# A change to a kernel

A Trainium2 kernel in raw Bass. Each change is traced through the code before it is run; then its result is given, and at the end why.

## The inputs

From the reference program:

~~~python
D_MODEL = 1024
BATCH = 1
SEQ = 512
DEPTH = 2
DEC_BATCH = 8
DEC_SEQ = 4
PAST_LEN = 2048
PAGE_SIZE = 128
D_MIX = D_MODEL
H_A = 4
DK_A = 128
DV_A = 128
CONV_W = 4
DELTA_CHUNK = 64
H_B = 4
HD_B = 64
DILATED = ((128, 1), (512, 4), (2048, 16))
MAX_WINDOW = 2048
WIN_STEPS = 128
BLK = 128
H_C = 4
DC = 32
DV_C = 2 * DC
NUM_BUCKETS = 32
REL_MAX_DIST = 2048
H_BIAS = H_B + H_C
D_FF = 2816
EPS = 1e-6
A_QK = H_A * DK_A
A_V = H_A * DV_A
A_CONV_CH = 2 * A_QK + A_V
A_Z = A_V
B_W = H_B * HD_B
C_QK = H_C * 2 * DC
C_V = H_C * DV_C
PROJ_SPLITS = (A_CONV_CH, A_CONV_CH + A_Z, A_CONV_CH + A_Z + H_A, A_CONV_CH + A_Z + 2 * H_A,
               A_CONV_CH + A_Z + 2 * H_A + 3 * B_W)
D_IN = PROJ_SPLITS[-1] + 2 * C_QK + C_V
kernel_name = 'hybrid_delta_dilated_diff_decoder_step'
~~~

The reference program's inputs, by name, type and shape:

~~~text
x_prompt: float32 [1, 512, 1024]
x_sample: float32 [8, 4, 1024]
state_delta: float32 [2, 8, 4, 128, 128]
state_conv: float32 [2, 8, 3, 1536]
cache_win_k: float32 [2, 8, 2048, 4, 64]
cache_win_v: float32 [2, 8, 2048, 4, 64]
cache_k: float32 [2, 160, 128, 4, 64]
cache_v: float32 [2, 160, 128, 4, 64]
page_table: int32 [8, 16]
w_in: float32 [2, 1024, 3592]
conv_w: float32 [2, 4, 1536]
a_log: float32 [2, 4]
dt_bias: float32 [2, 4]
a_norm_w: float32 [2, 128]
lambda_q1: float32 [2, 32]
lambda_k1: float32 [2, 32]
lambda_q2: float32 [2, 32]
lambda_k2: float32 [2, 32]
c_norm_w: float32 [2, 64]
rel_bias: float32 [32, 8]
w_out: float32 [2, 1024, 1024]
norm_ffn1: float32 [2, 1024]
w1_gate: float32 [2, 1024, 2816]
w1_up: float32 [2, 1024, 2816]
w1_down: float32 [2, 2816, 1024]
norm_mix: float32 [2, 1024]
norm_ffn2: float32 [2, 1024]
w2_gate: float32 [2, 1024, 2816]
w2_up: float32 [2, 1024, 2816]
w2_down: float32 [2, 2816, 1024]
final_norm: float32 [1024]
~~~

## The kernel

This version passes the check below. Parts that the changes do not touch are left out, as marked.

~~~python
from contextlib import ExitStack
import numpy as np
import concourse.bass as bass
from concourse import mybir
F32 = mybir.dt.float32
I32 = mybir.dt.int32
U32 = mybir.dt.uint32
ACT = mybir.ActivationFunctionType
ALU = mybir.AluOpType
AX = mybir.AxisListType.X
ds = bass.ds
D, DEPTH, FF, EPS = 1024, 2, 2816, 1e-6
SEQ, NB_S, T_S = 512, 8, 4
NS = NB_S * T_S
NT = SEQ + NS
HALF = NT // 2
KD = D // 128
NF = FF // 128
NH, DK, CONV_CH, CONV_W = 4, 128, 1536, 4
D_IN = 3592
BA_COL, BC_COL = 2048, 2056
NZ = 28
PAST, PAGE, PAGES, POOL_PAGES = 2048, 128, 16, 160
U_TAB = 2304
U_MAX = PAST + T_S - 1
NEG = -1.0e30
RING = 4
KEYS_B = 896
LV = 26
def columns():
    at, where = 0, {}
    for name, n in (("ident", 128), ("ones", 128), ("tri", 128), ("neg", 128), ("blk64", 128), ("flip", 128),
                    ("lm", 7 * 128), ("tri4", 32), ("neg4", 32), ("blk4", 32), ("bsel", 8), ("comb", 64),
                    ("offc", 16), ("offb", 8), ("m0", 1), ("m1", 1), ("eps", 1), ("one", 1), ("lam0", 2), ("oml", 2), ("p32", 1)):
        where[name] = (at, at + n)
        at += n
    return where, at
def constant_arrays():
    where, n = columns()
    c = np.zeros((128, n), np.float32)
    def put(name, a):
        lo, hi = where[name]
        c[:a.shape[0], lo:hi] = a.reshape(a.shape[0], -1)
# ... lines 44 to 76 left out
    put("lam0", np.tile(lam0, (128, 1)))
    put("oml", np.tile(1.0 - lam0, (128, 1)))
# ... lines 79 to 94 left out
SIGNALS = (
# ... lines 96 to 111 left out
def trunk(nc, A, O, scratch):
    where, n_const = columns()
    with ExitStack() as ctx:
        def sb(name, *shape, dt=F32):
            return ctx.enter_context(nc.sbuf_tensor(name, [128, *shape], dt))
        xT = sb("residual", KD, NT)
        hT = sb("normed_or_mixed", KD, NT)
# ... lines 119 to 140 left out
        ps = ctx.enter_context(nc.psum_tensor("banks", [128, 8, 512], F32))
        flat = ps[:, :, :].rearrange("p b n -> p (b n)")
        def C(name, rows=128):
            lo, hi = where[name]
            return con[0:rows, lo:hi]
        def carve(tensor, start, *shape):
            n = int(np.prod(shape))
            v = tensor[:, start:start + n]
            if len(shape) == 2:
                v = v.rearrange("p (a b) -> p a b", a=shape[0])
            if len(shape) == 3:
                v = v.rearrange("p (a b c) -> p a b c", a=shape[0], b=shape[1])
            return v, start + n
        hidden, _ = carve(work, 0, NF, NT)
        gated, _ = carve(work, NF * NT, 2, NT)
# ... lines 156 to 158 left out
        table, t_end = carve(work, e_end, U_TAB)
        strip_raw, s_end = carve(work, 0, 8, SEQ)
        win_b, _ = carve(work, s_end + 1100, U_MAX + 1)
        win_c, _ = carve(work, t_end, U_MAX + 1)
# ... lines 163 to 237 left out
        def qc_of(b, pair):
            return qc_all[:, 256 * b + 128 * pair:256 * b + 128 * pair + 128]
        def qb_of(b, pair):
            return qb_all[:, 256 * b + 128 * pair:256 * b + 128 * pair + 128]
        def maps(u):
            return 1 if u < 16 else 2
        def qk_of(u, mp):
            head = u // 4 % 4
            if u < 16:
                return 16 + head // 2, 18 + head // 2, 64 * (head % 2), 64
            return 22 + head // 2, 24 + head // 2, 64 * (head % 2) + 32 * mp, 32
# ... lines 249 to 254 left out
        for n in SIGNALS:
            s[n] = ctx.enter_context(nc.semaphore(n))
        block = ctx.enter_context(nc.Block())
        def alone(eng):
            eng.sem_inc(s["passed"], 1)
        def window_block(blk):
            return (128 * blk, 128) if blk < 4 else (512 + 96 * (blk - 4), 96)
        def half(bank, h):
            return ps[:, bank + h, 0:HALF]
        def both(bank):
            return ps[:, bank:bank + 2, 0:HALF]
        def tok(v):
            return v.rearrange("p (h n) -> p h n", h=2)
        def over(v, n):
            return v.unsqueeze(2).broadcast_to([v.shape[0], v.shape[1], n])
        def per_head(v, n=4):
            return v.unsqueeze(1).broadcast_to([v.shape[0], n, v.shape[1]])
        @block.sync
        def _(sp):
            def ld(dst, src, name, inc=16):
                return sp.dma_start(dst, src).then_inc(s[name], inc)
            ld(con[:, :], A["consts"], "in_const")
            ld(x_rows[:, 0:4, :], A["x_prompt"][0].rearrange("(t p) d -> p t d", p=128), "in_x")
            ld(x_rows[0:NS, 4, :], A["x_sample"].rearrange("b t d -> (b t) d"), "in_x")
            ld(vec_rows_a[0:96, :], A["conv_w"].rearrange("l j (c p) -> (l j c) p", p=128), "in_vec")
            for l in range(DEPTH):
                for i, name in enumerate(("norm_ffn1", "norm_mix", "norm_ffn2")):
                    ld(vec_rows_b[LV * l + 8 * i:LV * l + 8 * i + 8, :],
                       A[name][l].rearrange("(k p) -> k p", p=128), "in_vec")
                ld(vec_rows_b[LV * l + 24:LV * l + 25, :], A["a_norm_w"][l:l + 1], "in_vec")
                for h in range(2):
                    ld(vec_rows_b[LV * l + 25:LV * l + 26, 64 * h:64 * h + 64], A["c_norm_w"][l:l + 1], "in_vec")
            ld(vec_rows_b[2 * LV:2 * LV + 8, :], A["final_norm"].rearrange("(k p) -> k p", p=128), "in_vec")
            ld(relb[0:32, :], A["rel_bias"], "in_bias")
            ld(relb[32:34, :], A["pick"], "in_bias")
            ld(bucket_rows[0:34, :], A["buckets"], "in_bias")
            for i, name in enumerate(("lambda_q1", "lambda_k1", "lambda_q2", "lambda_k2")):
                ld(lam_rows[:, i, :], A[name].rearrange("l d -> (l d)").partition_broadcast(128), "in_lam")
            ld(a_log_c, A["a_log"].rearrange("l h -> (l h)").partition_broadcast(128), "in_lam")
            ld(dt_c, A["dt_bias"].rearrange("l h -> (l h)").partition_broadcast(128), "in_lam")
            for l in range(DEPTH):
                ld(all_ba[:, l], A["w_in"][l, :, BA_COL:BC_COL].rearrange("(k p) n -> p k n", p=128), "in_lam")
            for pg in range(4):
                src = bass.AP(tensor=A["page_table"].tensor, offset=pg, ap=[[0, 32], [4, 32]])
                sp.dma_start(page_of[32 * pg:32 * pg + 32, :], src, allow_slow_non_contiguous=True).then_inc(s["in_pages"], 16)
            sp.wait_ge(s["setup_ev"], 11)
            ld(scratch[:, :], table[0:8, :], "table_out")
            sp.wait_ge(s["table_out"], 16)
            for h in range(8):
                src = bass.AP(tensor=scratch.tensor, offset=h * U_TAB + U_MAX - 384 - 127, ap=[[1, 128], [1, SEQ]])
                ld(strip_raw[:, h, :], src, "in_strip")
            for step in range(T_S):
                off = T_S - 1 - step
                for b in range(4):
                    ld(win_c[32 * b + step:32 * b + 32:4, 0:PAST + T_S],
                       bass.AP(tensor=scratch.tensor, offset=4 * U_TAB + off, ap=[[U_TAB, 4], [0, 2], [1, PAST + T_S]]),
                       "in_rows")
                ld(win_b[step:128:4, 0:PAST + T_S],
                   bass.AP(tensor=scratch.tensor, offset=off, ap=[[0, 8], [U_TAB, 4], [1, PAST + T_S]]), "in_rows")
            def load_gate(l, w, f, slot):
                for i, name in enumerate((f"w{w + 1}_gate", f"w{w + 1}_up")):
                    dst = wslot[:, slot, 1024 * i:1024 * i + 1024].rearrange("p (k n) -> p k n", k=KD)
                    src = A[name][ds(l, 1), :, ds(f * 128, 128)].rearrange("l (k p) n -> p (l k) n", p=128)
                    ld(dst, src, f"w_loaded{slot}")
            def load_down(l, w, o, slot):
                dst = wslot[:, slot, 0:11 * 128].rearrange("p (k n) -> p k n", k=11)
                src = A[f"w{w + 1}_down"][ds(l, 1), slot * 1408:slot * 1408 + 1408, ds(o * 128, 128)]
                ld(dst, src.rearrange("l (k p) n -> p (l k) n", p=128), f"w_loaded{slot}", 32)
            def load_wide(l, name, col, slot):
                dst = wslot[:, slot, :].rearrange("p (k n) -> p k n", k=KD)
                src = A[name][ds(l, 1), :, ds(col, 256)].rearrange("l (k p) n -> p (l k) n", p=128)
                ld(dst, src, f"w_loaded{slot}", 32)
            def ffn_loads(l, w):
                it = l * 2 + w
                for slot in range(2):
                    if w == 0:
                        sp.wait_ge(s["down_half" if slot == 0 else "down_done"], it * 8 + 1)
                    else:
                        sp.wait_ge(s["out_done"], l * 8 + 6 + 2 * slot)
                    load_gate(l, w, slot, slot)
                with sp.Fori(1, 11) as j:
                    for slot in range(2):
                        sp.wait_ge(s["gu_done"], it * 22 + j * 2 + slot - 1)
                        load_gate(l, w, j * 2 + slot, slot)
                for slot in range(2):
                    sp.wait_ge(s["gu_done"], it * 22 + 21 + slot)
                    load_down(l, w, 0, slot)
                with sp.Fori(1, 8) as o:
                    for slot in range(2):
                        sp.wait_ge(s["down_half" if slot == 0 else "down_done"], it * 8 + o + 1)
                        load_down(l, w, o, slot)
            with sp.Fori(0, DEPTH) as l:
                sp.wait_ge(s["x_new"], l * 3 + 1)
                ld(conv_in[0:24, :], A["state_conv"][ds(l, 1)].rearrange("l b j c -> (l b j) c"), "conv_in")
                ffn_loads(l, 0)
                for slot in range(2):
                    sp.wait_ge(s["down_half" if slot == 0 else "down_done"], l * 16 + 8 + 1)
                    load_wide(l, "w_in", slot * 256, slot)
                with sp.Fori(1, 4) as j:
                    for slot in range(2):
                        sp.wait_ge(s["proj_done"], l * 28 + 4 * j + 2 * slot - 2)
                        load_wide(l, "w_in", j * 512 + slot * 256, slot)
                with sp.Fori(4, 7) as j:
                    for slot in range(2):
                        sp.wait_ge(s["proj_done"], l * 28 + 4 * j + 2 * slot - 2)
                        load_wide(l, "w_in", j * 512 + slot * 256 + 8, slot)
                for slot in range(2):
                    sp.wait_ge(s["proj_done"], l * 28 + 26 + 2 * slot)
                    load_wide(l, "w_out", slot * 256, slot)
                sp.wait_ge(s["state_done"], l * 5 + 5)
                for h in range(NH):
                    ld(t["st"][:, h], A["state_delta"][ds(l, 1), :, h].rearrange("l b k v -> k (l b) v"), "st_in")
                def load_window(name, dst, n, slot, sem):
                    rows = A[name][ds(l, 1), ds(n, 1)].rearrange("l b p h d -> (l b p) (h d)")
                    ld(dst[:, slot, 0:4, :], rows[1536:2048].rearrange("(p r) c -> p r c", r=4), sem)
                    ld(dst[0:96, slot, 4:8, :], rows[0:1536].rearrange("(a r) c -> a r c", r=16)[:, 0:4, :], sem)
                sp.wait_ge(s["ck_free"], l * 32 + 32 + 4)
                for slot in range(2):
                    load_window("cache_win_k", b_rows, slot, slot, f"bk_in{slot}")
                sp.wait_ge(s["cv_free"], l * 32 + 32 + 4)
                for slot in range(2):
                    load_window("cache_win_v", bv_rows, slot, slot, f"bv_in{slot}")
                for name, dst, tag in (("cache_win_k", b_rows, "bk"), ("cache_win_v", bv_rows, "bv")):
                    with sp.Fori(1, 4) as j:
                        for slot in range(2):
                            sp.wait_ge(s[tag + "_free"], l * 8 + j * 2 + slot + 1)
                            alone(sp)
                            load_window(name, dst, j * 2 + slot, slot, f"{tag}_in{slot}")
                for slot in range(2):
                    sp.wait_ge(s["out_done"], l * 8 + 2 + 2 * slot)
                    load_wide(l, "w_out", 512 + slot * 256, slot)
                ffn_loads(l, 1)
        @block.gpsimd
        def _(gp):
            def st(dst, src, name):
                return gp.dma_start(dst, src).then_inc(s[name], 16)
            with gp.Fori(0, DEPTH) as l:
                gp.wait_ge(s["rows_a"], l * 5 + 5)
# ... lines 393 to 405 left out
                def load_chunk(name, n):
                    tag, dst = ("ck", c_rows) if name == "cache_k" else ("cv", cv_rows)
                    gp.wait_ge(s[tag + "_free"], l * 32 + n + 1)
                    alone(gp)
                    rows = A[name].rearrange("l n (k r) h d -> (l n k) (r h d)", r=4)
                    gp.indirect_dma_start(dst[:, n % RING].rearrange("p r c -> p (r c)"), None, rows,
                                          bass.IndirectOffsetOnAxis(ap=lay_rows[:, n:n + 1], axis=0))\
                        .then_inc(s[f"{tag}_in{n % RING}"], 16)
                gp.wait_ge(s["layer_vecs"], l + 1)
                for n in range(0, 12):
                    load_chunk("cache_k", n)
# ... lines 417 to 439 left out
        def _(pe):
# ... lines 441 to 447 left out
            def turn(out, in_, rows=128):
                return pe.transpose(out, in_, ident[0:rows, 0:rows])
            pe.wait_ge(s["in_const"], 16)
            pe.wait_ge(s["in_x"], 32)
            for i in range(1, 6):
                if i > 2:
                    pe.wait_ge(s["setup_ev"], i - 2)
                bank = 2 * (i % 2)
                n = 128 if i < 5 else NS
# ... lines 457 to 459 left out
                mm.then_inc(s["setup_mm"], 1)
            pe.wait_ge(s["setup_ev"], 4)
            pe.wait_ge(s["in_vec"], 16 * (1 + DEPTH * 6 + 1))
            turn(ps[:, 0, 0:96], vec_rows_a[0:96, :], 96)
            turn(ps[:, 0, 96:156], vec_rows_b[0:60, :], 60).then_inc(s["setup_mm"], 1)
            pe.wait_ge(s["in_bias"], 48)
            for c in range(5):
                i, n = 7 + c, min(512, U_TAB - 512 * c)
                pe.wait_ge(s["setup_ev"], i - 2)
                pe.matmul(ps[0:8, 2 * (i % 2), 0:n], relb[0:34, :], bucket_rows[0:34, 512 * c:512 * c + n],
                          start=True, stop=True).then_inc(s["setup_mm"], 1)
            pe.wait_ge(s["in_strip"], 128)
            for h in range(8):
                i = 12 + h
                pe.wait_ge(s["setup_ev"], i - 2)
                pe.matmul(ps[:, 2 * (i % 2), :], C("flip"), strip_raw[:, h, :],
                          start=True, stop=True).then_inc(s["setup_mm"], 1)
            def norm(n):
                pe.wait_ge(s["sq_added"], n * 8 + 9)
                for h in range(2):
                    mm = pe.matmul(half(0, h), C("ones"), gated[:, 0, h * HALF:(h + 1) * HALF], start=True, stop=True)
                mm.then_inc(s["ssq_done"], 1)
            def ffn(l, w):
                it = l * 2 + w
                fill = l * 47 + 28 * w
                def gate_up(j, slot):
                    pe.wait_ge(s[f"w_loaded{slot}"], (fill + j + 1) * 32)
                    pe.wait_ge(s["gu_free"], it * 22 + j * 2 + slot + 1)
                    for i in range(2):
                        for k in range(KD):
                            if isinstance(j, int) and slot == 0 and i == 0:
                                pe.wait_ge(s["h_done"], (l * 3 + 2 * w) * 8 + k + 1)
                            at = 1024 * i + 128 * k
                            for h in range(2):
                                mm = pe.matmul(half(4 * slot + 2 * i, h), wslot[:, slot, at:at + 128],
                                               hT[:, k, h * HALF:(h + 1) * HALF], start=k == 0, stop=k == KD - 1)
                    mm.then_inc(s["gu_done"], 1)
                for slot in range(2):
                    gate_up(0, slot)
                with pe.Fori(1, 11) as j:
                    for slot in range(2):
                        gate_up(j, slot)
                pe.wait_ge(s["gu_free"], it * 22 + 22 + 2)
                alone(pe)
                with pe.Fori(0, 4) as j:
                    for u in range(2):
                        pe.wait_ge(s["down_free"], it * 8 + j * 2 + u + 1)
                        for part in range(2):
                            pe.wait_ge(s[f"w_loaded{part}"], (fill + 11 + j * 2 + u + 1) * 32)
                            for q in range(11):
                                for h in range(2):
                                    mm = pe.matmul(half(4 * u, h), wslot[:, part, 128 * q:128 * q + 128],
                                                   hidden[:, 11 * part + q, h * HALF:(h + 1) * HALF],
                                                   start=part == 0 and q == 0, stop=part == 1 and q == 10)
                            mm.then_inc(s["down_done" if part else "down_half"], 1)
            def square_sums(base, u, ones, sqb, bank=0):
                pe.wait_ge(s["gsq"], base + u + 1)
                pe.wait_ge(s["gsqrt"], base + u + 1)
                for h in range(2):
                    mm = pe.matmul(half(bank + 2 * u, h), ones, sqb[:, u, h * HALF:(h + 1) * HALF],
                                   start=True, stop=True)
                mm.then_inc(s["gmm"], 1)
            def project(l):
                def fill(j, slot, bank, back):
                    pe.wait_ge(s[f"w_loaded{slot}"], (l * 47 + 19 + j + 1) * 32)
                    for u in range(2):
                        pe.wait_ge(s["proj_v" if u else "proj_a"], l * 14 + j * 2 + slot + 3 - back)
                        for k in range(KD):
                            if isinstance(j, int) and slot == 0 and u == 0:
                                pe.wait_ge(s["h_done"], (l * 3 + 1) * 8 + k + 1)
                            at = 256 * k + 128 * u
                            for h in range(2):
                                mm = pe.matmul(half(bank + 2 * u, h), wslot[:, slot, at:at + 128],
                                               hT[:, k, h * HALF:(h + 1) * HALF], start=k == 0, stop=k == KD - 1)
                        mm.then_inc(s["proj_done"], 1)
# ... lines 535 to 699 left out
            def group_c(l, g):
                G = l * 2 + g
                pe.wait_ge(s["cq"], G + 1)
                def scores(n):
                    pe.wait_ge(s["kt_a"], G * 16 + n + 1)
                    pe.wait_ge(s["kt_v"], G * 16 + n + 1)
                    for pair in range(2):
                        mm = pe.matmul(ps[:, n % 4, :], qc_of(n // 4, pair), c_kt[:, n % 2, pair, :],
                                       start=n < 4 and pair == 0, stop=n >= 12 and pair == 1)
                    mm.then_inc(s["cs_mm"], 1)
# ... lines 710 to 728 left out
                for blk in range(16):
                    pe.matmul(ps[:, blk // 8, 64 * (blk % 8):64 * (blk % 8) + 64], c_s[:, 128 * blk:128 * blk + 128],
                              comb[:, :], start=True, stop=True)
                pe.matmul(ps[0:NS, 2, 0:64], c_s[:, PAST:PAST + NS], comb[:, :], start=True, stop=True).then_inc(s["cpt_mm"], 1)
                pe.wait_ge(s["cpt_sb"], G + 1)
                for n in range(16):
# ... lines 735 to 751 left out
            def sample_b(l):
                pe.wait_ge(s["bq"], l + 1)
                def scores(b):
                    pe.wait_ge(s["bkt_a"], l * 8 + b + 1)
                    pe.wait_ge(s["bkt_v"], l * 8 + b + 1)
                    for pair in range(2):
                        for i, n in ((0, 512), (1, 384)):
                            mm = pe.matmul(ps[:, i, 0:n], qb_of(b, pair), b_kt[:, b % 2, pair, 512 * i:512 * i + n],
                                           start=b == 0 and pair == 0, stop=b == 7 and pair == 1)
                    mm.then_inc(s["bs_mm"], 1)
# ... lines 762 to 775 left out
                for b in range(NB_S):
                    for pair in range(2):
                        mm = pe.matmul(ps[:, 2, 0:NS], qb_of(b, pair), z[:, 18 + pair, SEQ:NT],
                                       start=b == 0 and pair == 0, stop=b == 7 and pair == 1)
                mm.then_inc(s["bsn"], 1)
# ... lines 781 to 804 left out
                def scores(u):
                    if u >= 2:
                        pe.wait_ge(s["p_max"], l * 32 + u - 1)
                    for mp in range(maps(u)):
                        tq, tk, lo, n = qk_of(u, mp)
                        q0, wid = 128 * (u % 4), 128 * (u % 4 + 1)
                        mm = pe.matmul(ps[:, 2 * (u % 2) + mp, 0:wid], z[lo:lo + n, tq, q0:q0 + 128], z[lo:lo + n, tk, 0:wid],
                                       start=True, stop=True)
                    mm.then_inc(s["p_mm"], 1)
                def turned(u):
                    pe.wait_ge(s["p_soft"], l * 32 + u + 1)
                    if u >= 2:
                        pe.wait_ge(s["ppt_sb"], l * 32 + u - 1)
                    for kb in range(u % 4 + 1):
                        mm = turn(ps[:, 4 + u % 2, 128 * kb:128 * kb + 128], p_s[:, u % 2, 0, 128 * kb:128 * kb + 128])
                    mm.then_inc(s["ppt_mm"], 1)
                def values(u):
                    pe.wait_ge(s["ppt_sb"], l * 32 + u + 1)
                    if u >= 2:
                        pe.wait_ge(s["p_out"], l * 32 + u - 1)
                    v0 = 128 * (u // 8)
                    for kb in range(u % 4 + 1):
                        mm = pe.matmul(ps[:, 6 + u % 2, 0:128], vtok[:, kb, v0:v0 + 128], p_pt[:, u % 2, kb, :],
                                       start=kb == 0, stop=kb == u % 4)
                    mm.then_inc(s["po_mm"], 1)
                pe.wait_ge(s["b_out"], l + 1)
                scores(0)
                for u in range(32 + 2):
                    if u < 31:
                        scores(u + 1)
                    if 1 <= u < 33:
                        turned(u - 1)
                    if u >= 2:
                        values(u - 2)
            def w_out(l):
                pe.wait_ge(s["gdone"], l * 14 + 16)
                for o in range(8):
                    slot = o // 2 % 2
                    pe.wait_ge(s[f"w_loaded{slot}"], (l * 47 + 26 + o // 4 + 1) * 32)
                    if o >= 4:
                        pe.wait_ge(s["x_out"], l * 8 + o - 3)
                    for k in range(KD):
                        at = 256 * k + 128 * (o % 2)
                        for h in range(2):
                            mm = pe.matmul(half(2 * (o % 4), h), wslot[:, slot, at:at + 128],
                                           hT[:, k, h * HALF:(h + 1) * HALF], start=k == 0, stop=k == KD - 1)
                    mm.then_inc(s["out_done"], 1)
            with pe.Fori(0, DEPTH) as l:
                pe.wait_ge(s["layer_vecs"], l + 1)
                norm(l * 3)
                ffn(l, 0)
                pe.wait_ge(s["conv_in"], (l + 1) * 16)
                alone(pe)
                for c in range(12):
                    mm = turn(ps[:, 6, 24 * c:24 * c + 24], conv_in[0:24, 128 * c:128 * c + 128], 24)
                mm.then_inc(s["conv_in_mm"], 1)
                norm(l * 3 + 1)
                project(l)
                with pe.Fori(0, 4) as c:
                    chunk(l, c)
                sample_chunk(l)
                pe.wait_ge(s["st_new"], l * 4 + 4)
                alone(pe)
                for i in range(4):
                    pe.wait_ge(s["gsq"], l * 14 + 8 + i + 1)
                    for h in range(2):
                        mm = pe.matmul(half(2 * i, h), C("ones"), sq2[:, i % 2, h * HALF:(h + 1) * HALF],
                                       start=True, stop=True)
                    mm.then_inc(s["gmm"], 1)
                pe.wait_ge(s["gsqrt"], l * 14 + 8 + 4 + 2)
                alone(pe)
                with pe.Fori(0, 2) as g:
                    group_c(l, g)
                sample_b(l)
                prompt(l)
                for u in range(2):
# ... lines 881 to 886 left out
            for b in range(5):
                n = 128 if b < 4 else NS
                if b >= 2:
                    pe.wait_ge(s["y_rows"], b - 1)
                for k in range(KD):
                    at = 1024 * (b % 2) + 128 * k
                    mm = turn(flat[0:n, at:at + 128], hT[:, k, 128 * b:128 * b + n])
                mm.then_inc(s["y_mm"], 1)
        @block.scalar
        def _(act):
# ... lines 897 to 900 left out
            def copy(out, in_, scale=1.0):
                return act.activation(out, in_, ACT.Copy, scale=scale)
# ... lines 903 to 906 left out
            act.activation(lam_sum, lam_sum, ACT.Exp).then_inc(s["lam_exp"], 1)
            def square(n, k, done, count):
                act.wait_ge(s[done], count)
                act.wait_ge(s["sq_added"], n * 8 + k + 1)
                alone(act)
                act.activation(gated[:, 1, :], xT[:, ds(k, 1), :].rearrange("p a n -> p (a n)"), ACT.Square)\
                    .then_inc(s["sq_done"], 1)
            def norm(n):
                act.wait_ge(s["ssq_done"], n + 1)
                act.activation(tok(gated[:, 0, :]), both(0), ACT.Sqrt, bias=eps, scale=1.0 / D).then_inc(s["rms"], 1)
            def ffn(l, w):
                it = l * 2 + w
                with act.Fori(0, 11) as j:
                    for slot in range(2):
                        act.wait_ge(s["gu_done"], it * 22 + j * 2 + slot + 1)
                        act.wait_ge(s["gu_free"], it * 22 + j * 2 + slot + 1)
                        act.activation(tok(gated[:, slot, :]), both(4 * slot), ACT.Silu).then_inc(s["silu"], 1)
                with act.Fori(0, 8) as o:
                    square(l * 3 + 2 * w + 1, o, "down_free", it * 8 + o + 3)
            def tile_of(v, i):
                return v[:, ds(i, 1), :].rearrange("p a n -> p (a n)")
            def square_of(base, u, src, sqb):
                act.wait_ge(s["gmm"], base + u + 1)
                act.activation(sqb[:, u, :], src, ACT.Square).then_inc(s["gsq"], 1)
            def root_of(base, u, rnb, scale, bank=0):
                act.wait_ge(s["gmm"], base + u + 3)
                act.wait_ge(s["gdone"], base + u + 1)
                act.activation(tok(rnb[:, u, :]), both(bank + 2 * u), ACT.Sqrt, bias=eps, scale=scale).then_inc(s["gsqrt"], 1)
            def squares(base, src, sqb, rnb, scale):
                for u in range(2):
                    square_of(base, u, src(u), sqb)
                for u in range(2):
                    root_of(base, u, rnb, scale)
            def project(l):
                def evacuate(j, slot, bank):
                    act.wait_ge(s["proj_done"], l * 28 + j * 4 + slot * 2 + 1)
                    dst = z[:, ds(j * 4 + slot * 2, 1), :].rearrange("p a (h n) -> p (a h) n", h=2)
                    copy(dst, both(bank)).then_inc(s["proj_a"], 1)
# ... lines 945 to 971 left out
            def two(bank):
                return ps[:, bank, 0:256].rearrange("p (h n) -> p h n", h=2)
            def stage(c, names, done):
                for name in names:
                    i = ("qc", "kc", "vc").index(name)
                    last = copy(m[name][:, :, :], z[:, 4 * i:4 * i + 4, ds(c * 128, 128)])
                last.then_inc(s[done], 1)
            def chunk(l, c, more):
# ... lines 980 to 1002 left out
                if more:
                    stage(c + 1, ("qc",), "staged_q")
                copy(hT[:, 0:4, ds(c * 128, 128)], ps[:, 3, :].rearrange("p (h n) -> p h n", h=4)).then_inc(s["o_out"], 1)
            def sample_chunk(l):
                act.wait_ge(s["state_done"], l * 5 + 5)
                for i, name in enumerate(("qc", "kc", "vc")):
                    last = copy(t[name][:, :, :], z[:, 4 * i:4 * i + 4, SEQ:NT])
                last.then_inc(s["x_act"], 1)
                act.wait_ge(s["x_dt"], l + 1)
# ... lines 1012 to 1016 left out
                for h in range(NH):
                    hs = slice(128 * h, 128 * h + 128)
                    copy(t["KB"][0:NS, h, :], ps[0:NS, 0, hs], sbege[0:NS, h:h + 1])
                    copy(t["KD"][0:NS, h, :], ps[0:NS, 0, hs], skde[0:NS, h:h + 1])
                    last = copy(t["VB"][0:NS, h, :], ps[0:NS, 1, hs], t["bB"][0:NS, h, 0:1])
                last.then_inc(s["x_act"], 1)
# ... lines 1023 to 1026 left out
            def group_c(l, g):
                G = l * 2 + g
# ... lines 1029 to 1043 left out
                    copy(b_kt[:, b % 2, 0, :], flat[:, 2048:2048 + KEYS_B]).then_inc(s["bkt_a"], 1)
                act.wait_ge(s["b_max"], l + 1)
                act.activation(b_s[:, :], b_s[:, :], ACT.Exp, bias=c_mx[:, 1:2], accum_out=c_mx[:, 2:3]).then_inc(s["b_exp"], 1)
                act.wait_ge(s["bpt_mm"], l + 1)
                copy(b_pt[:, 0:4, :], flat[:, 0:512].rearrange("p (k n) -> p k n", k=4))
                copy(b_pt[0:96, 4:8, :], flat[0:96, 512:1024].rearrange("p (k n) -> p k n", k=4))
                copy(b_pt[0:NS, 8, :], ps[0:NS, 2, 0:128]).then_inc(s["bpt_sb"], 1)
                act.wait_ge(s["bv_free"], l * 8 + 10)
                copy(pv_rows[0:16, :, :], flat[0:16, 2048:4096].rearrange("p (b n) -> p b n", b=8)).then_inc(s["b_pv"], 1)
            def prompt(l):
                for u in range(33):
                    if u < 32:
                        wid = 128 * (u % 4 + 1)
                        act.wait_ge(s["p_max"], l * 32 + u + 1)
                        for mp in range(maps(u)):
                            row = p_s[:, u % 2, mp, 0:wid]
                            last = act.activation(row, row, ACT.Exp, bias=p_mx[:, u % 2, 2 + mp:3 + mp],
                                                  accum_out=p_mx[:, u % 2, 4 + mp:5 + mp])
                        last.then_inc(s["p_exp"], 1)
                    if u >= 1:
                        v = u - 1
                        n = v % 4 + 1
                        act.wait_ge(s["ppt_mm"], l * 32 + v + 1)
                        if v >= 2:
                            act.wait_ge(s["po_mm"], l * 32 + v - 1)
                        copy(p_pt[:, v % 2, 0:n, :], ps[:, 4 + v % 2, 0:128 * n].rearrange("p (k n) -> p k n", k=n))\
                            .then_inc(s["ppt_sb"], 1)
            for k in range(KD):
                square(0, k, "x_new", 1)
            with act.Fori(0, DEPTH) as l:
                norm(l * 3)
                ffn(l, 0)
                norm(l * 3 + 1)
                project(l)
                act.wait_ge(s["gdone"], l * 14 + 10)
                alone(act)
                stage(0, ("kc", "vc"), "staged_kv")
                stage(0, ("qc",), "staged_q")
                with act.Fori(0, 3) as c:
                    chunk(l, c, True)
                chunk(l, 3, False)
                sample_chunk(l)
                act.activation(z[:, 12:16, :], z[:, 12:16, :], ACT.Silu)
                act.wait_ge(s["x_so"], l + 1)
                alone(act)
                act.drain()
                for i in range(4):
                    act.wait_ge(s["gmm"], l * 14 + 8 + i + 1)
                    act.activation(sq2[:, i % 2, :], hT[:, i, :], ACT.Square).then_inc(s["gsq"], 1)
                for i in range(4):
                    act.wait_ge(s["gmm"], l * 14 + 8 + i + 3)
                    act.activation(tok(rn4[:, i, :]), both(2 * i), ACT.Sqrt, bias=eps, scale=1.0 / DK).then_inc(s["gsqrt"], 1)
                with act.Fori(0, 2) as g:
                    group_c(l, g)
                sample_b(l)
                prompt(l)
                act.wait_ge(s["p_out"], l * 32 + 32)
                squares(l * 14 + 12, lambda u: hT[:, 6 + u, :], sq2, rn4, 1.0 / 64)
                for o in range(8):
                    square(l * 3 + 2, o, "x_out", l * 8 + o + 1)
                norm(l * 3 + 2)
                ffn(l, 1)
            norm(6)
        @block.vector
        def _(dve):
            for name in ("gu_free", "down_free", "proj_v", "gdone"):
                dve.sem_inc(s[name], 2)
            dve.sem_inc(s["sq_added"], 1)
            cp = dve.tensor_copy
            stt = dve.scalar_tensor_tensor
            dve.memset(small[:, 32:160], 0.0)
            dve.drain()
            dve.wait_ge(s["in_const"], 16)
            dve.wait_ge(s["in_lam"], 16 * 8)
            for i in range(2):
                dve.tensor_tensor(lam_prod[:, i, :], lam_rows[:, 2 * i, :], lam_rows[:, 2 * i + 1, :], ALU.mult)
            dve.drain()
            for i in range(2):
                for l in range(DEPTH):
                    last = dve.reduce_sum(small[:, 16 + 2 * i + l:17 + 2 * i + l], lam_prod[:, i, 32 * l:32 * l + 32], AX)
            last.then_inc(s["lam_sums"], 1)
            dve.wait_ge(s["lam_exp"], 1)
            dve.tensor_tensor(lam_all, lam_sum[:, 0:2], lam_sum[:, 2:4], ALU.subtract)
            dve.drain()
            dve.tensor_tensor(lam_all, lam_all, C("lam0"), ALU.add)
            for i in range(1, 6):
                n = 128 if i < 5 else NS
                dve.wait_ge(s["setup_mm"], i)
                at = 1024 * (i % 2)
                cp(xT[:, :, 128 * (i - 1):128 * (i - 1) + n],
                   flat[:, at:at + 8 * n].rearrange("p (k n) -> p k n", k=KD)).then_inc(s["setup_ev"], 1)
            dve.drain().then_inc(s["x_new"], 1)
            dve.wait_ge(s["setup_mm"], 6)
            cp(cols_conv[:, :], ps[:, 0, 0:96])
            cp(cols_norm[:, :], ps[:, 0, 96:156]).then_inc(s["setup_ev"], 1)
            for c in range(5):
                i, n = 7 + c, min(512, U_TAB - 512 * c)
                dve.wait_ge(s["setup_mm"], i)
                cp(table[0:8, 512 * c:512 * c + n], ps[0:8, 2 * (i % 2), 0:n]).then_inc(s["setup_ev"], 1)
            for h in range(8):
                i = 12 + h
                dve.wait_ge(s["setup_mm"], i)
                cp(strips[:, h, :], ps[:, 2 * (i % 2), :]).then_inc(s["setup_ev"], 1)
            dve.wait_ge(s["in_rows"], 16 * 5 * T_S)
            for g in range(2):
                dve.tensor_tensor(bias_cn[:, g, :].rearrange("p (b t) -> p b t", b=8), per_head(win_c[:, PAST:PAST + T_S], 8),
                                  over(C("offc")[:, 8 * g:8 * g + 8], T_S), ALU.add)
            dve.tensor_tensor(bias_bn[:, :].rearrange("p (b t) -> p b t", b=8), per_head(win_b[:, PAST:PAST + T_S], 8),
                              over(C("offb"), T_S), ALU.add)
            cp(bias_b[:, 0:512].rearrange("p (r k) -> p r k", r=4), win_b[:, 1536:PAST].rearrange("p (k r) -> p r k", r=4))
            cp(bias_b[:, 512:KEYS_B].rearrange("p (r k) -> p r k", r=4),
               win_b[:, 0:1536].rearrange("p (k r) -> p r k", r=16)[:, 0:4, :])
            cp(bias_c[:, 0:PAST].rearrange("p (c r k) -> p c r k", c=4, r=4),
               win_c[:, 0:PAST].rearrange("p (c k r) -> p c r k", c=4, r=4))
            dve.wait_ge(s["in_pages"], 64)
            cp(row_f[:, :], page_of[:, :])
            dve.drain()
            dve.tensor_scalar(row_f[:, :], row_f[:, :], float(PAGE // 4), C("p32"), ALU.mult, ALU.add)
            dve.drain()
            for l in range(DEPTH):
                dve.tensor_scalar(key_rows[:, l, :], row_f[:, :], float(l * POOL_PAGES * PAGE // 4), None, ALU.add)
            dve.drain()
            def add_square(n, k):
                dve.wait_ge(s["sq_done"], n * 8 + k + 1)
                dve.tensor_tensor(gated[:, 0, :], gated[:, 0, :], gated[:, 1, :], ALU.add).then_inc(s["sq_added"], 1)
                dve.drain()
            def norm(n, gains):
                dve.wait_ge(s["rms"], n + 1)
                rstd = gated[:, 0, :]
                dve.reciprocal(rstd, rstd)
                dve.drain()
                for k in range(KD):
                    stt(hT[:, k, :], xT[:, k, :], gains[:, k:k + 1], rstd, ALU.mult, ALU.mult).then_inc(s["h_done"], 1)
            def ffn(l, w):
                it = l * 2 + w
                with dve.Fori(0, 11) as j:
                    for slot in range(2):
                        dve.wait_ge(s["silu"], it * 22 + j * 2 + slot + 1)
                        dst = hidden[:, ds(j * 2 + slot, 1), :].rearrange("p a (h n) -> p (a h) n", h=2)
                        dve.tensor_tensor(dst, tok(gated[:, slot, :]), both(4 * slot + 2), ALU.mult).then_inc(s["gu_free"], 1)
                dve.drain()
                dve.memset(gated[:, 0, :], 0.0)
                dve.drain()
                with dve.Fori(0, 4) as j:
                    for u in range(2):
                        dve.wait_ge(s["down_done"], it * 8 + j * 2 + u + 2)
                        x = xT[:, ds(j * 2 + u, 1), :].rearrange("p a (h n) -> p (a h) n", h=2)
                        stt(x, both(4 * u), 0.5, x, ALU.mult, ALU.add).then_inc(s["down_free"], 1)
                        add_square(l * 3 + 2 * w + 1, j * 2 + u)
                dve.drain().then_inc(s["x_new"], 1)
            def tile_of(v, i):
                return v[:, ds(i, 1), :].rearrange("p a n -> p (a n)")
            def tile_pair(v, g):
                return v[:, ds(g * 2, 2), :]
            def inverse_root(base, u, rnb):
                dve.wait_ge(s["gsqrt"], base + u + 3)
                dve.reciprocal(rnb[:, u, :], rnb[:, u, :])
                dve.drain()
            def project(l):
                def evacuate(j, slot, bank):
                    dve.wait_ge(s["proj_done"], l * 28 + j * 4 + slot * 2 + 2)
                    dst = z[:, ds(j * 4 + slot * 2 + 1, 1), :].rearrange("p a (h n) -> p (a h) n", h=2)
                    cp(dst, both(bank + 2)).then_inc(s["proj_v"], 1)
                def convolve(c, u):
                    zc, acc = tile_of(z, c), cvt[:, u, :]
                    zs = zc[:, SEQ:NT].rearrange("p (b t) -> p b t", b=8)
                    acc_s = acc[:, SEQ:NT].rearrange("p (b t) -> p b t", b=8)
                    xc = xs[:, ds(c, 1), :, :].rearrange("p a b t -> p (a b) t")
                    tail = conv_tail[:, ds(c, 1), :].rearrange("p a n -> p (a n)")
                    cp(tail[:, 0:3], zc[:, SEQ - 3:SEQ])
                    cp(tail[:, 3:27].rearrange("p (b j) -> p b j", b=8), zs[:, :, 1:4])
                    cp(xc[:, :, 3:7], zs)
# ... lines 1216 to 1264 left out
            def four(bank, n=128):
                return ps[:, bank, 0:4 * n].rearrange("p (h n) -> p h n", h=4)
            def two(bank):
                return ps[:, bank, 0:256].rearrange("p (h n) -> p h n", h=2)
            def spread(c):
                cp(m["gB"][:, :, :], over(gdec[:, ds(c, 1), :].rearrange("p a h -> p (a h)"), 128))
                cp(m["bB"][:, :, :], over(beta[:, ds(c, 1), :].rearrange("p a h -> p (a h)"), 128)).then_inc(s["gb"], 1)
# ... lines 1272 to 1321 left out
            def sample_chunk(l):
                q = slice(0, NS)
                def four_s(bank):
                    return ps[0:NS, bank, 0:128].rearrange("p (h n) -> p h n", h=4)
# ... lines 1326 to 1362 left out
                dve.wait_ge(s["x_o"], l + 1)
                dve.tensor_tensor(hT[:, 0:4, SEQ:NT], t["QS"][:, :, :], four(4, NS), ALU.add).then_inc(s["x_so"], 1)
                dve.drain()
                for h in range(NH):
# ... lines 1367 to 1375 left out
            def add_state(l, h):
                dve.wait_ge(s["x_s"], l * 4 + h + 1)
                at = 3072 if h % 2 else 0
                dve.tensor_tensor(t["st"][:, h], t["st"][:, h], flat[:, at:at + 1024].rearrange("p (b v) -> p b v", b=8),
                                  ALU.add).then_inc(s["st_new"], 1)
            def group_c(l, g):
                G = l * 2 + g
# ... lines 1383 to 1423 left out
            def sample_b(l):
# ... lines 1425 to 1427 left out
                for pair in range(2):
                    for h2 in range(2):
                        rows = slice(64 * h2, 64 * h2 + 64)
                        off = 128 * pair + (2 * pair + h2) * 4
                        dst = qb_all.rearrange("p (b x) -> p b x", b=8)[rows, :, off:off + 4]
                        last = cp(dst, z[rows, 16 + pair, SEQ:NT].rearrange("p (b t) -> p b t", b=8))
                last.then_inc(s["bq"], 1)
                for b in range(NB_S):
# ... lines 1436 to 1438 left out
                dve.wait_ge(s["bsn"], l + 1)
                stt(b_s[:, 0:KEYS_B], flat[:, 0:KEYS_B], scale, bias_b[:, :], ALU.mult, ALU.add)
                stt(b_s[:, KEYS_B:KEYS_B + NS], ps[:, 2, 0:NS], scale, bias_bn[:, :], ALU.mult, ALU.add)
                dve.drain()
                dve.reduce_max(c_mx[:, 0:1], b_s[:, :], AX)
# ... lines 1444 to 1450 left out
                for pair in range(2):
                    for h2 in range(2):
                        rows = slice(64 * h2, 64 * h2 + 64)
                        dst = hT[rows, 4 + pair, SEQ:NT].rearrange("p (b t) -> p b t", b=8)
                        at = 16 * pair + 4 * (2 * pair + h2)
                        src = ps[rows, 0, 0:256].rearrange("p (b x) -> p b x", b=8)[:, :, at:at + 4]
                        last = cp(dst, src)
                last.then_inc(s["b_out"], 1)
            def prompt(l):
                def logits(u):
# ... lines 1461 to 1465 left out
                    for mp in range(n):
                        stt(p_s[:, par, mp, 0:wid], ps[:, 2 * par + mp, 0:wid], scale, strips[:, u // 4, SEQ - wid:SEQ],
                            ALU.mult, ALU.add)
                    dve.drain()
                    dve.reduce_max(p_mx[:, par, 0:n], p_s[:, par, 0:n, 0:wid], AX)
                    dve.drain()
                    dve.tensor_scalar(p_mx[:, par, 2:2 + n], p_mx[:, par, 0:n], -1.0, None, ALU.mult).then_inc(s["p_max"], 1)
                def weights(u):
                    par, wid, n = u % 2, 128 * (u % 4 + 1), maps(u)
                    dve.wait_ge(s["p_exp"], l * 32 + u + 1)
                    dve.reciprocal(p_mx[:, par, 6:6 + n], p_mx[:, par, 4:4 + n])
                    dve.drain()
                    p0, p1 = p_s[:, par, 0, 0:wid], p_s[:, par, 1, 0:wid]
                    last = dve.tensor_scalar(p0, p0, p_mx[:, par, 6:7], None, ALU.mult)
                    if n == 2:
                        dve.tensor_scalar(p_mx[:, par, 5:6], p_mx[:, par, 7:8], lam, -1.0, ALU.mult, ALU.mult)
                        dve.drain()
                        last = stt(p0, p1, p_mx[:, par, 5:6], p0, ALU.mult, ALU.add)
                    last.then_inc(s["p_soft"], 1)
                def result(u):
                    head = u // 4
                    rows = slice(64 * (head % 2), 64 * (head % 2) + 64)
                    dve.wait_ge(s["po_mm"], l * 32 + u + 1)
                    cp(hT[rows, 4 + head // 2, 128 * (u % 4):128 * (u % 4) + 128], ps[rows, 6 + u % 2, 0:128])\
                        .then_inc(s["p_out"], 1)
                for u in range(35):
                    if u < 32:
                        logits(u)
                    if 1 <= u < 33:
                        weights(u - 1)
                    if u >= 3:
                        result(u - 3)
            dve.drain()
            dve.memset(gated[:, 0, :], 0.0)
            dve.drain()
            for k in range(KD):
                add_square(0, k)
            with dve.Fori(0, DEPTH) as l:
                cp(lay_conv[:, :], cols_conv[:, ds(l * 48, 48)])
                cp(lay_norm[:, :], cols_norm[:, ds(l * LV, LV)])
                cp(lam, lam_all[:, ds(l, 1)])
                cp(lay_rows[:, :], key_rows[:, ds(l, 1), :].rearrange("p l n -> p (l n)"))
                cp(ea, a_log_c[:, ds(l * 4, 4)])
                cp(dtb, dt_c[:, ds(l * 4, 4)])
                cp(lay_ba[:, :, :], all_ba[:, ds(l, 1)].rearrange("p l k n -> p (l k) n"))
                dve.drain()
                dve.tensor_scalar(sign, C("m1"), lam, -1.0, ALU.mult, ALU.mult)
                dve.tensor_tensor(cnorm, lay_norm[:, 25:26], C("oml")[:, ds(l, 1)], ALU.mult)
                dve.drain()
                dve.tensor_tensor(sign, sign, C("m0"), ALU.add).then_inc(s["layer_vecs"], 1)
                norm(l * 3, lay_norm[:, 0:8])
                ffn(l, 0)
                dve.wait_ge(s["conv_in_mm"], l + 1)
                cp(xs[:, :, :, 0:3], ps[:, 6, 0:288].rearrange("p (c b j) -> p c b j", c=12, b=8))
                norm(l * 3 + 1, lay_norm[:, 8:16])
                project(l)
                dve.drain()
                dve.memset(m["S"][:, :, :], 0.0).then_inc(s["state_done"], 1)
                spread(0)
                with dve.Fori(0, 3) as c:
                    chunk(l, c, True)
                chunk(l, 3, False)
                sample_chunk(l)
                dve.memset(qc_all, 0.0)
                dve.wait_ge(s["gsq"], l * 14 + 8 + 4)
                alone(dve)
                for i in range(4):
                    stt(hT[:, i, :], hT[:, i, :], lay_norm[:, 24:25], z[:, 12 + i, :], ALU.mult, ALU.mult)
                dve.drain()
                with dve.Fori(0, 2) as g:
# ... lines 1536 to 1538 left out
                for u in range(2):
                    inverse_root(l * 14 + 12, u, rn4)
                    o = hT[:, 6 + u, :]
                    stt(o, o, cnorm, rn4[:, u, :], ALU.mult, ALU.mult).then_inc(s["gdone"], 1)
                dve.drain()
                dve.memset(gated[:, 0, :], 0.0)
                dve.drain()
                for o in range(8):
                    dve.wait_ge(s["out_done"], l * 8 + o + 1)
                    dve.tensor_tensor(tok(xT[:, o, :]), tok(xT[:, o, :]), both(2 * (o % 4)), ALU.add).then_inc(s["x_out"], 1)
                    add_square(l * 3 + 2, o)
                dve.drain().then_inc(s["x_new"], 1)
                norm(l * 3 + 2, lay_norm[:, 16:24])
                ffn(l, 1)
# ... lines 1553 to 1558 left out
NAMES = ("x_prompt", "x_sample", "state_delta", "state_conv", "cache_win_k", "cache_win_v", "cache_k", "cache_v",
# ... lines 1560 to 1562 left out
OUTS = (("y_p", (1, SEQ, D)), ("y_s", (NB_S, T_S, D)), ("delta_p", (DEPTH, 1, NH, DK, DK)),
        ("delta_s", (DEPTH, NB_S, NH, DK, DK)), ("conv_p", (DEPTH, 1, 3, CONV_CH)), ("conv_s", (DEPTH, NB_S, 3, CONV_CH)),
        ("wk_p", (DEPTH, 1, SEQ, 4, 64)), ("wk_s", (DEPTH, NB_S, T_S, 4, 64)), ("wv_p", (DEPTH, 1, SEQ, 4, 64)),
        ("wv_s", (DEPTH, NB_S, T_S, 4, 64)), ("k_p", (DEPTH, 1, SEQ, 4, 64)), ("k_s", (DEPTH, NB_S, T_S, 4, 64)),
        ("v_p", (DEPTH, 1, SEQ, 4, 64)), ("v_s", (DEPTH, NB_S, T_S, 4, 64)))
def kernel(**inputs):
    import concourse.bacc as bacc
# ... lines 1570 to 1573 left out
    given.update(consts=consts, buckets=buckets, pick=pick)
    arrays, handles = {}, {}
    for name, value in given.items():
        a = np.ascontiguousarray(value)
        arrays["in_" + name] = a
        handles[name] = nc.dram_tensor("in_" + name, a.shape, mybir.dt.from_np(a.dtype), kind="ExternalInput").ap()
    outs = {name: nc.dram_tensor("out_" + name, shape, F32, kind="ExternalOutput").ap() for name, shape in OUTS}
    scratch = nc.dram_tensor("bias_tables", (8, U_TAB), F32, kind="Internal").ap()
# ... lines 1582 to 1585 left out
~~~

## The check

Each version is built for the chip and then run in the instruction-level simulator with its race detector on. The run must end, and the outputs must be finite and agree with the reference within bounds. A version can fail by a data race, a semaphore race, a deadlock, NaN or inf, wrong values, a read of memory that it has not written, or a refusal by the build. The simulator fills memory that was never written with NaN and refuses most reads of bytes that still belong to an earlier tile. The race detector takes semaphore waits and drains, with what follows from them, as order. Queue order serves between TensorE's matmuls and transposes, except in the row-tile case below; on another engine it does not order a compute instruction's write after an earlier compute instruction's read, whatever the distance. It also counts as data races, when nothing orders them, two engines on one PSUM bank and 32-partition quadrant, reads included; two matmuls from different row tiles of one tiling mode into one bank and quadrant; and two Pool instructions in which different Q7 cores both read or both write the same 16 partitions, the cores being counted from each operand's start partition. A wait on an engine's compute instruction covers its earlier compute instructions. Most reads of SBUF or PSUM bytes last written under another tensor's name are refused, padding included.

## Change 1, to the kernel above

~~~diff
--- before.py
+++ after.py
@@ -297,20 +297,6 @@
             for pg in range(4):
                 src = bass.AP(tensor=A["page_table"].tensor, offset=pg, ap=[[0, 32], [4, 32]])
                 sp.dma_start(page_of[32 * pg:32 * pg + 32, :], src, allow_slow_non_contiguous=True).then_inc(s["in_pages"], 16)
-            sp.wait_ge(s["setup_ev"], 11)
-            ld(scratch[:, :], table[0:8, :], "table_out")
-            sp.wait_ge(s["table_out"], 16)
-            for h in range(8):
-                src = bass.AP(tensor=scratch.tensor, offset=h * U_TAB + U_MAX - 384 - 127, ap=[[1, 128], [1, SEQ]])
-                ld(strip_raw[:, h, :], src, "in_strip")
-            for step in range(T_S):
-                off = T_S - 1 - step
-                for b in range(4):
-                    ld(win_c[32 * b + step:32 * b + 32:4, 0:PAST + T_S],
-                       bass.AP(tensor=scratch.tensor, offset=4 * U_TAB + off, ap=[[U_TAB, 4], [0, 2], [1, PAST + T_S]]),
-                       "in_rows")
-                ld(win_b[step:128:4, 0:PAST + T_S],
-                   bass.AP(tensor=scratch.tensor, offset=off, ap=[[0, 8], [U_TAB, 4], [1, PAST + T_S]]), "in_rows")
             def load_gate(l, w, f, slot):
                 for i, name in enumerate((f"w{w + 1}_gate", f"w{w + 1}_up")):
                     dst = wslot[:, slot, 1024 * i:1024 * i + 1024].rearrange("p (k n) -> p k n", k=KD)
@@ -850,7 +836,6 @@
                                            hT[:, k, h * HALF:(h + 1) * HALF], start=k == 0, stop=k == KD - 1)
                     mm.then_inc(s["out_done"], 1)
             with pe.Fori(0, DEPTH) as l:
-                pe.wait_ge(s["layer_vecs"], l + 1)
                 norm(l * 3)
                 ffn(l, 0)
                 pe.wait_ge(s["conv_in"], (l + 1) * 16)
@@ -1068,8 +1053,24 @@
                             act.wait_ge(s["po_mm"], l * 32 + v - 1)
                         copy(p_pt[:, v % 2, 0:n, :], ps[:, 4 + v % 2, 0:128 * n].rearrange("p (k n) -> p k n", k=n))\
                             .then_inc(s["ppt_sb"], 1)
+            act.wait_ge(s["x_new"], 1)
             for k in range(KD):
-                square(0, k, "x_new", 1)
+                act.activation(hT[:, k, :], xT[:, k, :], ACT.Square).then_inc(s["sq_done"], 1)
+            act.wait_ge(s["setup_ev"], 11)
+            act.dma_start(scratch[:, :], table[0:8, :]).then_inc(s["table_out"], 16)
+            act.wait_ge(s["table_out"], 16)
+            for h in range(8):
+                src = bass.AP(tensor=scratch.tensor, offset=h * U_TAB + U_MAX - 384 - 127, ap=[[1, 128], [1, SEQ]])
+                act.dma_start(strip_raw[:, h, :], src).then_inc(s["in_strip"], 16)
+            for step in range(T_S):
+                off = T_S - 1 - step
+                for b in range(4):
+                    act.dma_start(win_c[32 * b + step:32 * b + 32:4, 0:PAST + T_S],
+                                  bass.AP(tensor=scratch.tensor, offset=4 * U_TAB + off,
+                                          ap=[[U_TAB, 4], [0, 2], [1, PAST + T_S]])).then_inc(s["in_rows"], 16)
+                act.dma_start(win_b[step:128:4, 0:PAST + T_S],
+                              bass.AP(tensor=scratch.tensor, offset=off,
+                                      ap=[[0, 8], [U_TAB, 4], [1, PAST + T_S]])).then_inc(s["in_rows"], 16)
             with act.Fori(0, DEPTH) as l:
                 norm(l * 3)
                 ffn(l, 0)
@@ -1140,6 +1141,11 @@
                 i, n = 7 + c, min(512, U_TAB - 512 * c)
                 dve.wait_ge(s["setup_mm"], i)
                 cp(table[0:8, 512 * c:512 * c + n], ps[0:8, 2 * (i % 2), 0:n]).then_inc(s["setup_ev"], 1)
+            dve.memset(gated[:, 0, :], 0.0)
+            for k in range(KD):
+                dve.wait_ge(s["sq_done"], k + 1)
+                dve.drain()
+                dve.tensor_tensor(gated[:, 0, :], gated[:, 0, :], hT[:, k, :], ALU.add).then_inc(s["sq_added"], 1)
             for h in range(8):
                 i = 12 + h
                 dve.wait_ge(s["setup_mm"], i)
@@ -1495,11 +1501,6 @@
                         weights(u - 1)
                     if u >= 3:
                         result(u - 3)
-            dve.drain()
-            dve.memset(gated[:, 0, :], 0.0)
-            dve.drain()
-            for k in range(KD):
-                add_square(0, k)
             with dve.Fori(0, DEPTH) as l:
                 cp(lay_conv[:, :], cols_conv[:, ds(l * 48, 48)])
                 cp(lay_norm[:, :], cols_norm[:, ds(l * LV, LV)])
~~~

### Trace

1. The hunks, in order.
- SP: removes the `setup_ev` 11 wait, the `scratch` store (`table_out`), 8 `strip_raw` loads (`in_strip`) and 20 `win_c`/`win_b` loads (`in_rows`).
- PE: removes `pe.wait_ge(s["layer_vecs"], l + 1)` ahead of `norm(l * 3)`. This touches PSUM banks 0 and 1 and `gated[:, 0]`.
- ACT: the first eight squares go to `hT[:, k, :]` with `sq_done`, without `sq_added` waits. The DMAs removed from SP are issued here.
- DVE: memset of `gated[:, 0]` and eight adds (`sq_added`) now stand between the table copies and the strip copies.
- DVE: the old memset and the `add_square(0, k)` calls before the layer loop are removed.

2. SP hunk. Does any consumer lose a count? `in_strip` still receives 8*16 = 128, which meets `pe.wait_ge(s["in_strip"], 128)`. `in_rows` receives 4*(4+1)*16 = 320, which meets `16 * 5 * T_S` = 320. `table_out` receives 16 and is waited for at 16. All three counts close. SP now reaches the layer loop earlier, where `sp.wait_ge(s["x_new"], l * 3 + 1)` holds the `conv_in` load until the five `xT` copies are drained. Whether `conv_in` or `wslot` shares bytes with `bucket_rows` or the vector rows lies in omitted allocation lines, so nothing is concluded there.

3. ACT DMA legality and order. The Trainium skill's DMA page lists ACT as an HWDGE issuer for plain copies, and these neither cast nor accumulate. `act.wait_ge(s["setup_ev"], 11)` covers the table: five transposed-input copies give 1..5, the column copies give 6, and table copies c = 0..4 give 7..11. The `scratch` reads follow `act.wait_ge(s["table_out"], 16)`, the full completion count. No DRAM read precedes its write.

4. Can the new startup order deadlock? ACT needs `x_new` = 1, issued by DVE after i = 5, then issues eight squares. DVE copies the table up to `setup_ev` = 11, then needs `sq_done` = 1..8. ACT's squares wait on nothing DVE does later. ACT then issues the strip DMAs, PE waits for 128 on `in_strip`, and DVE waits for `setup_mm` = 12. ACT itself waits for `ssq_done` = 1 only after all its DMAs are issued. There is no cycle here.

5. DVE adds. k = 0: memset, wait for `sq_done` ≥ 1, drain, add `hT[:, 0]`, `sq_added` 1 → 2. k = 3: wait for 4, drain covers the previous add, `sq_added` → 5. k = 7: wait for 8, drain, `sq_added` → 9. The drain inside the loop closes the read-after-write on `gated[:, 0]`. The square of tile k has landed when `sq_done` reaches k+1. The later `square(1, 0)` asks for `sq_added` ≥ 9 and the later `add_square(1, 0)` for `sq_done` ≥ 9, both consistent.

6. Does the earlier memset of `gated[:, 0]` hit a setup buffer? It spans work columns 11968 to 12511. `strip_raw` ends at 4096, and `win_b` spans 5196 to 7247. `table` and `win_c` start from `e_end`, which is in an omitted line. That overlap remains unsettled and carries no weight.

7. The removed PE wait. What used to hold `norm(0)` back? Before the change, `sq_added` = 9 came from `add_square(0, 7)`, placed after every strip copy, and `layer_vecs` = 1 came later still. Now `sq_added` = 9 is reached in step 5, before DVE copies even strip 0. So `pe.wait_ge(s["sq_added"], n * 8 + 9)` with n = 0 says nothing about the strip copies.

8. The strip loop by hand, on `ps[:, 2 * (i % 2), :]`:
- h = 0: i = 12, bank 0, PE waits `setup_ev` ≥ 10.
- h = 1: i = 13, bank 2, waits for 11.
- h = 5: i = 17, bank 2, waits for 15.
- h = 6: i = 18, bank 0, waits for 16, which is the copy of h = 4 from bank 0.
- h = 7: i = 19, bank 2, waits for 17, which is the copy of h = 5.
DVE signals `setup_ev` = 18 after `cp(strips[:, 6, :], ps[:, 0, :])` and 19 after the copy from bank 2. PE never waits for 18 or 19 in this loop, and its printed end is followed directly by the definition of `norm`.

9. What does PE issue next in the layer loop? `norm(l * 3)` at l = 0: `sq_added` ≥ 9, already true, then `pe.matmul(half(0, h), C("ones"), gated[:, 0, ...], start=True, stop=True)`. `half(0, 0)` is `ps[:, 0, 0:272]`: bank 0, all four quadrants. DVE's copy of strip 6 reads `ps[:, 0, :]` after `setup_mm` ≥ 18 only. The strongest knowledge PE holds of DVE is `setup_ev` ≥ 17, which precedes that copy. Neither side waits on the other for this pair.

10. Could another edge close it? Strip matmul 19 is ordered before the norm matmul by TensorE order, yet that matmul needs only `setup_ev` 17. The `in_strip` wait concerns DMAs. `ssq_done` is signalled after the norm matmul. DVE's first wait fed by the norm is `rms`, which guards `rstd`, not bank 0. The write can therefore overwrite strip 6 in bank 0 while DVE is reading it. The Trainium skill's PSUM page says a TensorE write and a VectorE read on one bank and quadrant collide with an error and are not arbitrated, so bank 0 needs a semaphore guard.

11. Layer 1 for comparison: `norm(3)` waits for `sq_added` ≥ 33, whose last increment follows the final `stt(x, both(4 * u), ...)` of FFN 1 on DVE, so its bank reads are covered. The missing order is confined to the first norm.

12. Weighing. The counts, the DMA route and the startup waits close. The unordered pair is the DVE read of bank 0 for strip 6 against the norm's matmul into bank 0. It follows from printed waits on every schedule and sits at startup, ahead of any value comparison. Wrong strip values would be a secondary effect. The forecast is a data race on PSUM bank 0.

Verdict before the run: it fails with a data race (chance of passing: 4 in 100).

### Result

The version failed with a data race.

~~~text
PsumBankConflict: PSUM bank conflict (core 0): DVE READ(banks) and the earlier PE WRITE(banks) both use PSUM bank 0, partitions 0-31, and nothing orders them: the earlier instruction is PE instruction #56 and engine DVE is only synchronized with PE instructions through #54.
Prior Instruction I-1124 :  PE Matmult wait:S[sq_added]>=R[PE_tmp_1121] out=[dt.float32@banks_set:[[4096, 128], [1, 272]]] in=[dt.float32@hidden_or_projected_set+11968:[[15232, 128], [1, 272]], dt.float32@constants_set+128:[[1865, 128], [1, 128]]] start_tensor_calc=True stop_tensor_calc=True tile_size=(128, 128) tile_position=(0, 0) 
Current Instruction I-5070 : DVE TensorCopy wait:S[setup_mm]>=18 out=[dt.float32@prompt_bias_set+3072:[[4096, 128], [1, 512]]] in=[dt.float32@banks_set:[[4096, 128], [1, 512]]]  update:S[setup_ev]++1
~~~

## Trying a fix

Step 9 found this pair. The earlier PE write I-1124, which waits only on `sq_added`, is `norm(0)`'s first 272-column matmul. DVE copy I-5070 waits `setup_mm` 18 and raises `setup_ev` to 18. PE needs that copy finished; `setup_ev` 19 also covers strip 7 in bank 2.

~~~diff
--- before.py
+++ after.py
@@ -836,4 +836,5 @@
                                            hT[:, k, h * HALF:(h + 1) * HALF], start=k == 0, stop=k == KD - 1)
                     mm.then_inc(s["out_done"], 1)
+            pe.wait_ge(s["setup_ev"], 19)
             with pe.Fori(0, DEPTH) as l:
                 norm(l * 3)
~~~

The printed setup increments total 5 + 1 + 5 + 8 = 19, and DVE reaches 19 without needing the norm, so the wait closes both strip banks without deadlock. Layer 1 keeps its `sq_added` order, and `layer_vecs` stays removed from PE. The remaining risk is a hidden overlap: if `win_c` shares columns with `gated`, the early adds race with the window loads, since `e_end` is on a left-out line. That weighs moderately. Chance of passing: 76 in 100.

The patched version passed the check.

The run confirms that the wait orders both final strip copies before the layer loop; the patched version was not run on a chip. The patch cures the fault and keeps `layer_vecs` off PE. It gives up the overlap of the first norm's matmuls with those copies. A count of 18 would do: after the strip loop, bank 2 is next written behind an `h_done` wait, which covers strip 7's copy. The feared overlap of `win_c` and `gated`, a guess at a left-out line, did not show.

## Why change 1 failed

The check's rule decides: two engines on one PSUM bank and quadrant need an order, reads included. In the passing kernel the adds stood after the `cp(strips[:, h, :], ...)` loop, so their last count implied every strip copy, and the `layer_vecs` wait gave the same order again. The Trainium skill's PSUM page says that such an overlap raises `PSUM_COLLISION` and can give the reader wrong data; a norm write landing before the copy would also replace the first 272 of strip 6's 512 columns.

The trace in hindsight. The forecast was right, by the right cause. Steps 7 to 9 decided it, and they hold.

Step 6 has one false detail: "`table` and `win_c` start from `e_end`". The code gives `carve(work, e_end, U_TAB)` for `table` but `carve(work, t_end, U_MAX + 1)` for `win_c`. Its overlap doubt rested on the left-out line for `e_end`, and step 2's `conv_in` doubt on left-out allocations. The patched version keeps both placements and passes, which settles them for this check.

To carry over. When work that feeds a semaphore is moved earlier, or a wait is deleted, list the PSUM accesses that the old count or wait implied and check that the next access by another engine to each bank and quadrant is still ordered after them, above all the last copies of a loop that waits two behind.
